# A change to a kernel

A Trainium2 kernel in Tile. Each change is traced through the code before it is run; then its result is given, and at the end why.

## The reference

~~~python
import numpy as np
def setup_inputs():
    batch, seq, dim = 32, 512, 1024
    return {
        "x": np.random.randn(batch, seq, dim).astype(np.float32),
        "divisor": float(dim),
    }
def reference(x: np.ndarray, divisor: float) -> np.ndarray:
    return (np.sum(x, axis=-1) / divisor).astype(np.float32)
import numpy as _np_drawn
_drawn = setup_inputs
def setup_inputs():
    _np_drawn.random.seed(247205658)
    return _drawn()
~~~

## The kernel

This version passes the check below.

~~~python
import copy
import dataclasses
from contextlib import ExitStack
import concourse.bass as bass
import concourse.tile as tile
from concourse import bass_utils, mybir
from concourse._compat import with_exitstack
F32 = mybir.dt.float32
ADD = mybir.AluOpType.add
COPY = mybir.ActivationFunctionType.Copy
AX = mybir.AxisListType.X
SP = mybir.EngineType.SP
def start_loads_at_once(nc):
    first, body = nc.main_func.blocks[0], nc.main_func.blocks[1]
    loads = []
    for i in body.instructions:
        if i.engine == SP:
            if type(i).__name__ != "InstDMACopy" or (i.sync_info and i.sync_info.on_wait):
                break
            loads.append(i)
    names = {i.name for i in loads}
    assert names
    body.instructions = [i for i in body.instructions if i.name not in names]
    at = next(
        k for k, i in enumerate(first.instructions) if i.engine == SP and type(i).__name__ == "InstDrain"
    )
    first.instructions = first.instructions[:at] + loads + first.instructions[at:]
def with_sync(i, on_wait=None, on_update=None):
    s = i.sync_info
    return copy.replace(
        i,
        sync_info=mybir.SyncInfo(
            on_wait=s.on_wait if on_wait is None else on_wait,
            on_update=s.on_update if on_update is None else on_update,
        ),
    )
def latest_wait_first(nc):
    def rank(i, w):
        own = {"DVE": "DVE_", "Activation": "Activation_", "SP": "DVE_", "Pool": "DVE_"}
        if w.ant_name.startswith("DMAHW") and i.engine != SP:
            return 0
        return 1 if w.ant_name.startswith(own.get(str(i.engine).split(".")[-1], "?")) else 2
    for block in nc.main_func.blocks[1:2]:
        block.instructions = [
            with_sync(i, on_wait=tuple(sorted(i.sync_info.on_wait, key=lambda w: rank(i, w))))
            if i.sync_info and len(i.sync_info.on_wait) > 1
            else i
            for i in block.instructions
        ]
def close_while_storing(nc, landed):
    body, end = nc.main_func.blocks[1], nc.main_func.blocks[-1]
    store = [i for i in body.instructions if i.engine == SP and type(i).__name__ == "InstDMACopy"][-1]
    (lane,) = store.sync_info.on_update
    drain = end.instructions[0]
    assert drain.engine == SP and type(drain).__name__ == "InstDrain"
    needs = {w.id: w for w in drain.sync_info.on_wait}
    assert needs[lane.id].wait_value > lane.update_value
    needs[lane.id] = dataclasses.replace(
        needs[lane.id], wait_value=needs[lane.id].wait_value - lane.update_value
    )
    (done,) = [w for w in store.sync_info.on_wait if w.ant_name.startswith("DVE_")]
    assert needs[done.id].wait_value == done.wait_value
    del needs[done.id]
    own = dict(sync_type="semaphore", id=landed.num, ant_name=landed.name)
    add = mybir.SyncUpdate(update_mode="sem-add-imm", update_value=16, **own)
    sub = mybir.SyncUpdate(update_mode="sem-sub-imm", update_value=16, **own)
    last = nc.sync.wait_ge(landed, 16).ins
    assert nc.main_func.blocks[-1].instructions[-1].name == last.name
    body.instructions = [i for i in body.instructions if i.name != store.name]
    end.instructions = [
        with_sync(store, on_wait=store.sync_info.on_wait, on_update=(add,)),
        with_sync(drain, on_wait=tuple(needs.values())),
        *end.instructions[1:-1],
        with_sync(last, on_update=(sub,)),
    ]
@with_exitstack
def kernel_body(
    ctx: ExitStack,
    tc: tile.TileContext,
    x: bass.AP,
    divisor: float,
    out: bass.AP,
):
    nc = tc.nc
    landed = nc.alloc_semaphore("landed")
    nc.at_finalize(start_loads_at_once)
    nc.at_finalize(latest_wait_first)
    nc.at_finalize(lambda nc: close_while_storing(nc, landed))
    xf = x.flatten_outer_dims()
    N, D = xf.shape
    P = nc.NUM_PARTITIONS
    scale = 1.0 / float(divisor)
    J = N // P
    assert J * P == N
    F, L = 16, 16
    M = J - F - L
    W = M + L
    x_first = bass.AP(tensor=x.tensor, offset=0, ap=[[F * D, P], [D, F], [1, D]])
    x_main = bass.AP(tensor=x.tensor, offset=P * F * D, ap=[[W * D, P], [D, M], [1, D]])
    x_last = bass.AP(tensor=x.tensor, offset=P * F * D + M * D, ap=[[W * D, P], [D, L], [1, D]])
    o_first = bass.AP(tensor=out.tensor, offset=0, ap=[[F, P], [1, F]])
    o_main = bass.AP(tensor=out.tensor, offset=P * F, ap=[[W, P], [1, M]])
    o_last = bass.AP(tensor=out.tensor, offset=P * F + M, ap=[[W, P], [1, L]])
    first = [(2, 0), (14, 0)]
    main = [(14, 0)] * 5 + [(14, 4), (12, 5)]
    last = [(9, 4), (4, 2), (2, 1)]
    assert sum(n for n, _ in first) == F
    assert sum(n for n, _ in main) == M and sum(n for n, _ in last) == L - 1
    pad = ctx.enter_context(tc.tile_pool(name="pad", bufs=1))
    pad.tile([P, 224], F32, name="pad")
    bulk = ctx.enter_context(tc.tile_pool(name="bulk", bufs=3))
    one = ctx.enter_context(tc.tile_pool(name="one", bufs=1))
    psum = ctx.enter_context(tc.tile_pool(name="junk", bufs=4, space=bass.MemoryType.PSUM))
    c = 512
    t4 = one.tile([P, 4, D], F32, name="t4")
    t2 = one.tile([P, 2, D], F32, name="t2")
    pa = one.tile([P, 768], F32, name="pa")[:, :c]
    pb = one.tile([P, D - c + 16], F32, name="pb")[:, : D - c + 2]
    res0 = one.tile([P, F], F32, name="res0")
    res = one.tile([P, M], F32, name="res")
    fin = one.tile([P, L], F32, name="fin")
    nc.gpsimd.memset(pb[:, D - c :], 0.0)
    def load(dst, src):
        tc.keep_in_program_order(nc.sync.dma_start(out=dst, in_=src))
    def act_sum(dst, src, by=1.0):
        junk = psum.tile([P, D], F32, name="junk")
        nc.scalar.activation(junk, src, COPY, scale=by, accum_out=dst)
    def dve_mean(dst, src, by=scale):
        h = src.shape[-1] // 2
        nc.vector.tensor_tensor_reduce(
            out=src[:, :h], in0=src[:, :h], in1=src[:, h:], scale=by, scalar=0.0,
            op0=ADD, op1=ADD, accum_out=dst,
        )
    for loads, src, dst in ((first, x_first, res0), (main, x_main, res)):
        j = 0
        for rows, on_act in loads:
            t = bulk.tile([P, 14, D], F32, name="t")
            load(t[:, :rows, :], src[:, j : j + rows, :])
            d = rows - on_act
            for i in range(d, rows):
                act_sum(dst[:, j + i : j + i + 1], t[:, i, :])
            nc.vector.reduce_sum(out=dst[:, j : j + d], in_=t[:, :d, :], axis=AX)
            j += rows
        nc.gpsimd.tensor_scalar_mul(out=dst, in0=dst, scalar1=scale)
    j = 0
    for rows, on_act in last:
        t = bulk.tile([P, 14, D], F32, name="t")[:, :rows, :] if rows > 4 else t4 if rows == 4 else t2
        load(t, x_last[:, j : j + rows, :])
        d = rows - on_act
        for i in range(rows):
            if i < d:
                dve_mean(fin[:, j + i : j + i + 1], t[:, i, :])
            else:
                act_sum(fin[:, j + i : j + i + 1], t[:, i, :], by=scale)
        j += rows
    load(pa, x_last[:, j, :c])
    load(pb[:, : D - c], x_last[:, j, c:])
    tc.keep_in_program_order(nc.sync.dma_start(out=o_first, in_=res0))
    tc.keep_in_program_order(nc.sync.dma_start(out=o_main, in_=res))
    dve_mean(pb[:, D - c : D - c + 1], pa, by=1.0)
    dve_mean(fin[:, j:], pb)
    tc.keep_in_program_order(nc.sync.dma_start(out=o_last, in_=fin))
_INS = ['x', 'divisor']
_OUTS = [((32, 512), 'float32')]
_NUMBERS = {'divisor': 1024.0}
def kernel(**inputs):
    import numpy as _np
    import concourse.bacc as _bacc
    import concourse.tile as _tile
    from concourse import mybir as _mybir
    from concourse.bass_utils import run_bass_kernel_spmd as _run
    nc = _bacc.Bacc("TRN2", target_bir_lowering=False, num_devices=1)
    arrays, args = {}, []
    for name in _INS:
        if name in _NUMBERS:
            args.append(_NUMBERS[name])
            continue
        a = _np.ascontiguousarray(inputs[name])
        if a.dtype.kind in "iu":
            a = a.astype(_np.int64)
        arrays[f"in_{name}_dram"] = a
        args.append(nc.dram_tensor(f"in_{name}_dram", a.shape, _mybir.dt.from_np(a.dtype), kind="ExternalInput").ap())
    for i, (shape, dtype) in enumerate(_OUTS):
        dt = _mybir.dt.from_np(_np.dtype(dtype))
        args.append(nc.dram_tensor(f"out_{i}_dram", shape, dt, kind="ExternalOutput").ap())
    with _tile.TileContext(nc) as tc:
        kernel_body(tc, *args)
    r = _run(nc, [arrays], core_ids=[0])
    got = tuple(r.results[0][f"out_{i}_dram"] for i in range(len(_OUTS)))
    return got[0]
~~~

## The check

Each version is built for the chip and then run in the instruction-level simulator with its race detector on. The run must end, and the outputs must be finite and agree with the reference within bounds. A version can fail by a data race, a semaphore race, a deadlock, NaN or inf, wrong values, a read of memory that it has not written, or a refusal by the build. The simulator fills memory that was never written with NaN and refuses most reads of bytes that still belong to an earlier tile. Tile gives a tile its slot at its first write; tiles of one tag take their slots in the order in which the code first writes them, while other ready work may be reordered; a deadlock over slots is found when the kernel is built.

## Change 1, to the kernel above

~~~diff
--- before.py
+++ after.py
@@ -10,6 +10,8 @@
 COPY = mybir.ActivationFunctionType.Copy
 AX = mybir.AxisListType.X
 SP = mybir.EngineType.SP
+DVE = mybir.EngineType.DVE
+POOL = mybir.EngineType.Pool
 def start_loads_at_once(nc):
     first, body = nc.main_func.blocks[0], nc.main_func.blocks[1]
     loads = []
@@ -26,7 +28,7 @@
     )
     first.instructions = first.instructions[:at] + loads + first.instructions[at:]
 def with_sync(i, on_wait=None, on_update=None):
-    s = i.sync_info
+    s = i.sync_info or mybir.SyncInfo(on_wait=(), on_update=())
     return copy.replace(
         i,
         sync_info=mybir.SyncInfo(
@@ -49,29 +51,48 @@
         ]
 def close_while_storing(nc, landed):
     body, end = nc.main_func.blocks[1], nc.main_func.blocks[-1]
+    own = dict(sync_type="semaphore", id=landed.num, ant_name=landed.name)
+    def update(mode, value):
+        return (mybir.SyncUpdate(update_mode=mode, update_value=value, **own),)
     store = [i for i in body.instructions if i.engine == SP and type(i).__name__ == "InstDMACopy"][-1]
     (lane,) = store.sync_info.on_update
-    drain = end.instructions[0]
+    (done,) = [w for w in store.sync_info.on_wait if w.ant_name.startswith("DVE_")]
+    others = tuple(w for w in store.sync_info.on_wait if w.id != done.id)
+    result = [i for i in body.instructions if i.engine == DVE and i.sync_info and i.sync_info.on_update][-1]
+    (count,) = result.sync_info.on_update
+    assert (count.id, count.update_mode, count.update_value) == (done.id, "sem-inc", 1)
+    drain, *rest = end.instructions
     assert drain.engine == SP and type(drain).__name__ == "InstDrain"
     needs = {w.id: w for w in drain.sync_info.on_wait}
     assert needs[lane.id].wait_value > lane.update_value
     needs[lane.id] = dataclasses.replace(
         needs[lane.id], wait_value=needs[lane.id].wait_value - lane.update_value
     )
-    (done,) = [w for w in store.sync_info.on_wait if w.ant_name.startswith("DVE_")]
     assert needs[done.id].wait_value == done.wait_value
-    del needs[done.id]
-    own = dict(sync_type="semaphore", id=landed.num, ant_name=landed.name)
-    add = mybir.SyncUpdate(update_mode="sem-add-imm", update_value=16, **own)
-    sub = mybir.SyncUpdate(update_mode="sem-sub-imm", update_value=16, **own)
-    last = nc.sync.wait_ge(landed, 16).ins
+    needs[done.id] = dataclasses.replace(done, wait_value=done.wait_value - 1)
+    def first(engine, among):
+        i = next(i for i in among if i.engine == engine)
+        assert type(i).__name__ == "InstDrain"
+        return i
+    enter, gather = first(SP, rest), first(POOL, rest)
+    last = nc.sync.wait_ge(landed, 17).ins
     assert nc.main_func.blocks[-1].instructions[-1].name == last.name
-    body.instructions = [i for i in body.instructions if i.name != store.name]
+    body.instructions = [
+        with_sync(i, on_update=update("sem-inc", 1)) if i.name == result.name else i
+        for i in body.instructions
+        if i.name != store.name
+    ]
+    issued = dataclasses.replace(done, id=landed.num, ant_name=landed.name, wait_value=1)
     end.instructions = [
-        with_sync(store, on_wait=store.sync_info.on_wait, on_update=(add,)),
-        with_sync(drain, on_wait=tuple(needs.values())),
-        *end.instructions[1:-1],
-        with_sync(last, on_update=(sub,)),
+        with_sync(drain, on_wait=others),
+        enter,
+        with_sync(store, on_wait=(issued,), on_update=update("sem-add-imm", 16)),
+        *(
+            with_sync(i, on_wait=tuple(needs.values())) if i.name == gather.name else i
+            for i in rest
+            if i.name not in (enter.name, last.name)
+        ),
+        with_sync(last, on_update=update("sem-sub-imm", 17)),
     ]
 @with_exitstack
 def kernel_body(
~~~

### Trace

1. Hunks in order.
- Imports: adds the engine names `DVE` and `POOL`.
- `with_sync`: an instruction whose `sync_info` is empty now gets an empty `SyncInfo`.
- `close_while_storing`, first part: takes apart the last store's waits into `done` (on the DVE_ semaphore) and `others`, and finds `result`, the last DVE instruction with an update.
- Second part: `needs[done.id]` stays, lowered by 1; `enter` and `gather` are the first SP and Pool instructions after the closing drain.
- Third part: `result` increments `landed` by 1 instead of DVE_; the store waits for `landed` 1 and adds 16; the final wait becomes 17 and the subtraction 17. The closing waits move to Pool's drain. No tile, pool tag, PSUM bank, shape or index changes.

2. Which instruction is `result`? The kernel ends with `dve_mean(pb[:, D - c : D - c + 1], pa, by=1.0)`, then `dve_mean(fin[:, j:], pb)`. Let DVE_ stand at N after the last increment. The assertion `(count.id, count.update_mode, count.update_value) == (done.id, "sem-inc", 1)` fixes the semaphore and step, and `needs[done.id].wait_value == done.wait_value` says the last store waits for the same value as the end of the kernel. The last incrementing DVE instruction is therefore the one that brings N. The final mean reads `pb[:, D-c]`, written by the mean before it, so it cannot come earlier than that one; the earlier fin, res and res0 work comes from loads issued before `pa` and `pb`. `result` is the final mean.

3. Does any wait still demand DVE_ >= N, now that DVE_ stops at N-1? Two held it: the store and the closing drain. The store's is replaced by `wait_on=(issued,)` in effect, with `wait_value=1` on `landed`. The drain's becomes `wait_value=done.wait_value - 1` and goes to Pool. Other body instructions could need N only if they used the final mean's outputs, the column `fin[:, 15]` and the left half of `pb`, or overwrote bytes that it reads or writes. The column's only reader is `o_last`; its source `pb` is never reused, since `one` has bufs=1 and each tile its own name. No waiter is stranded.

4. Values of `landed`, by hand. Start 0. `result` completes: 1. The store on SP is released at >= 1 and is issued; its completion adds 16, reaching 17. `nc.sync.wait_ge(landed, 17)` passes and subtracts 17: back to 0. Step 3 wrote `wait_on`; the argument is named `on_wait`, and the code uses that name, so the call is legal.

5. Can a different increment meet either wait? For >= 1 the only other increment is the store's own 16, which cannot exist before the store is issued behind that wait. For >= 17 the sum 1 + 16 needs both in full. The Trainium skill's DMA page says that an HWDGE DMA may jump its semaphore to 16 - k at once and that only the full 16 means landed. From base 1, partial counts reach at most 16, below 17. An incorrect threshold of 16 here would have been an early pass; 17 is exact. The same page advises a dedicated semaphore that is 0 at first DMA use. Here it is 1 at that use and shared with DVE. The arithmetic stays sound because the +1 is complete before the DMA issues; whether a checker rejects the mixing is not shown by the printed lines, and leaves some risk.

6. Data order for the store's read of `fin`, 128 x 16 floats. Column 15 comes from `result`, covered by `landed` 1, attached to the engine instruction itself and so fired at its completion. Earlier columns by DVE: formerly the wait for N covered all. Does the +1 alone? `with_sync(i, on_update=update("sem-inc", 1))` keeps `result`'s own waits. It reads the scalar column written by the preceding DVE mean, so Tile's tracking gives it a same-engine wait at the preceding count, N-1; the DVE queue is also strict FIFO. All earlier DVE increments are in before `result` starts.

7. Columns summed by ACT: last-group chunks have 4, 2 and 1 of them, written with `accum_out=dst`. Their Activation wait, if the store carried one, is in `others`. It goes to `with_sync(drain, on_wait=others)`, the SP instruction placed ahead of `enter` and the store. SP passes this wait before it issues the store, so the ACT writes remain ordered. Any wait that was absent was one SP had already observed in the body, where it still stands, or one implied by the store's DVE_ wait, in whose place the +1 of `result` on `landed` now stands. The lane wait, if any, likewise comes ahead; the store no longer touches that lane, so `needs[lane.id]` less 16 is the right total.

8. The closing barrier. SP formerly waited for everything but the last store's completion before joining. Now SP joins through `enter` after `others` only, and Pool's drain holds `needs`. Could Tile's semaphores be cleared while increments are on the way? The barrier's bodies are left out. The code names Pool's drain `gather`, and it comes ahead of all else that Pool does in this block; no engine completes an all-engine barrier until Pool has taken part. Every lane, ACT, Pool and DVE_ count up to N-1 is waited for there, so a clear afterwards meets nothing outstanding. `result` waits on DVE_ itself, but it stands ahead of DVE's own part in the barrier.

9. Does replacing `gather`'s waits drop a barrier wait? `on_wait=tuple(needs.values())` overwrites. If Pool's drain held the arrivals of the other engines, the barrier would lose them. The new fallback `i.sync_info or mybir.SyncInfo(...)` is telling: store, `drain`, `result` and `last` all carry sync info, and multi-wait instructions do too, so only `gather` can need it. That points to a bare drain with nothing to lose, the waits for arrivals following as separate instructions. This is inferred; the deciding lines are not printed.

10. Deadlock? SP stops at the store until DVE's final mean is done. That mean needs `pa`, `pb` and the memset column, all loaded or set in the body, none behind the barrier. SP has already signalled through `enter`, if its update sits there; if it sits later, it comes after `result`, still finite. Pool waits only for counts the body delivers. Moving `enter` forward in the list changes no engine's order, since it was SP's first in `rest`. `last` is excluded from `rest` by name; it was appended after the unpacking `drain, *rest`, and if `rest` is a copy, it is not in it anyway. It appears exactly once.

11. Does a clear touch `landed` in flight? It is allocated apart by `alloc_semaphore`, and its addition outlives the barrier by design. The new +1 comes before DVE joins, and SP's subtraction follows its 17 wait on the last line. The unseen clear's range is the one remaining question; an already outstanding +16 in the earlier design needed the same exclusion.

12. Operand legality: no compute operand changes; updates use modes `sem-inc`, `sem-add-imm` and `sem-sub-imm`. The wait copy via `dataclasses.replace(done, ...)` keeps the comparison mode with id and name replaced.

13. Weighing: no certain fault was met. The riskiest new access is the store's read of `fin` behind `landed` >= 1, closed by `with_sync(drain, on_wait=others)` together with `result`'s retained waits. The residual doubts are the mixed DVE/DMA semaphore and the unprinted barrier. The forecast is a pass; should it fail, a semaphore race is the likeliest form.

Verdict before the run: it passes the check (chance of passing: 77 in 100).

### Result

The version passed the check. It also gave the right result on a Trainium2 chip.

## Why change 1 passed

A near version deadlocked:

~~~text
DeadlockException: Deadlock detected!
simulate(): machine quiescent with 5 timeline(s) still parked — deadlock:
  Core 0: SP is stuck at I-198 (Drain, just before kernel.py:183): DVE_49 (Sem104) is 18 and must be >= 19. Everything found on this core that adds to it has run; DVE I-262 (ISA, kernel.py:151) is the last in program order.
  Core 0: PE is stuck at I-202 (EventSemaphore): barrier_Pool_Activation_PE_DVE_SP_release (Sem97) is 0 and must be >= 1. PL I-209 (EventSemaphore, just before kernel.py:207) would add 4, but comes 1 instruction after I-208, where PL is stuck; 1 more instruction would add to it.
[cut]
~~~

From that version to this one:

~~~diff
--- before.py
+++ after.py
@@ -58,5 +58,5 @@
     (lane,) = store.sync_info.on_update
     (done,) = [w for w in store.sync_info.on_wait if w.ant_name.startswith("DVE_")]
-    others = tuple(w for w in store.sync_info.on_wait if w is not done)
+    others = tuple(w for w in store.sync_info.on_wait if w.id != done.id)
     result = [i for i in body.instructions if i.engine == DVE and i.sync_info and i.sync_info.on_update][-1]
     (count,) = result.sync_info.on_update
~~~

The change moves the last DVE increment away from DVE_: `result` now does `update("sem-inc", 1)` on `landed`, so DVE_ ends one short of its old total. The code therefore decides the case by a simple rule: no wait left in the program may ask for the old total.

Two waits held it. The closing drain's copy is lowered by `wait_value=done.wait_value - 1` and moved to Pool's drain. The store's copy is replaced by `issued`, and the store's remaining waits go to SP's drain as `others`. That tuple is the weak place. `if w.id != done.id` removes the DVE_ wait by semaphore number.

The near version wrote `w is not done`. Its run shows SP at a Drain where DVE_49 "is 18 and must be >= 19", with every adder already run. That is the old total surviving in `others`. Likely each read of `sync_info.on_wait` gives new objects, so the identity test removed nothing; the message does not say this. PE then waited for a release that Pool had not reached.

With the id test, SP's drain passes and the store waits for `landed` 1. The final wait for 17 needs both 1 and the full 16, since partial DMA counts reach at most 1 + 15 = 16. The DMA page supplies the rule that only the full 16 means landed.

The trace in hindsight. Steps 3 to 5 decided the forecast: DVE_ totals, then `landed` 0, 1, 17, 0. Step 3 asked the right question but never tested how `others` drops `done`; step 7 followed that tuple only for the ACT and lane waits. The riskiest line thus stayed unquoted. In step 3 "`wait_on=(issued,)`" is false: the code has `on_wait=(issued,)`, as step 4 corrected. Steps 8, 9 and 11 rested on unprinted barrier and clear lines, and step 6 on an unprinted same-engine wait. The pass settles, for the simulator, the mixed DVE/DMA semaphore of step 5 and the barrier doubt; the correct chip result is separate evidence from one reported outcome.

To carry over. When a change takes an increment off a semaphore, list every wait that held the old total and check the exact filter that removes each one. A filter by object identity over rebuilt wait lists can leave it in place.
